# Modulated GLA, HGRN and mLSTM token mixer with feed-forward block

A Trainium2 kernel in Tile, and a series of changes to it. Each change is traced through the code, then its result is given.

The kernel works on 2048 tokens in four quarters of 512. At the start `ada` loads slices of `w_ada` into tiles that borrow slots of pool `m1` by tag, sums them against `cond` either in an accumulator `acc` on VectorE or directly on the PE, and writes the modulation columns `mod` and `A1`. `h_stats` and `h_k` normalize and modulate each quarter, and `inproj` multiplies the high and low F32R parts of the operands in three passes and stores the projections in DRAM tiles, while `pump` interleaves the recurrent work of `block_pass` and `mix`. After that `outproj`, `f1`, `f2` and `final` run per quarter. Tile orders everything by data dependencies and by slots, which are taken at a tile's first write and freed after its last access.

## The inputs

The reference program's inputs, by name, type and shape:

~~~text
x: float32 [1, 2048, 1024]
c: float32 [1, 1024]
w_ada: float32 [1, 1024, 6144]
b_ada: float32 [1, 6144]
norm_mix: float32 [1, 1024]
norm_mlp: float32 [1, 1024]
w_in: float32 [1, 1024, 3736]
gla_w_gate: float32 [1, 16, 192]
gla_b_gate: float32 [1, 192]
gla_norm: float32 [1, 64]
hgrn_lb_logits: float32 [1, 384]
hgrn_norm: float32 [1, 64]
mlstm_conv: float32 [1, 4, 512]
mlstm_gate_b: float32 [1, 8]
mlstm_norm: float32 [1, 256]
w_out: float32 [1, 1024, 1024]
w_ff1: float32 [1, 1024, 4096]
w_ff2: float32 [1, 4096, 1024]
final_norm: float32 [1024]
~~~

## The kernel

This version passes the check below. Parts that the changes do not touch are left out, as marked.

~~~python
import numpy as np
from contextlib import ExitStack
import concourse.bass as bass
from concourse import mybir
F32 = mybir.dt.float32
F32R = mybir.dt.float32r
AF = mybir.ActivationFunctionType
ALU = mybir.AluOpType
AX = mybir.AxisListType
PSUM = bass.MemoryType.PSUM
DRAM = bass.MemoryType.DRAM
P = 128
S = 2048
D = 1024
KT = D // P
TQ = 512
NQ = S // TQ
EPS = 1e-6
NEG = -1e30
GW, HW_, MW = 384, 384, 256
OFF = {}
_o = 0
for _n, _w in (("gq", 192), ("gk", 192), ("gv", 384), ("glow", 16), ("gout", 384),
               ("hq", 384), ("hf", 384), ("hi", 384), ("hout", 384),
               ("mqk", 512), ("mv", 256), ("mi", 4), ("mf", 4), ("mout", 256)):
    OFF[_n] = (_o, _w)
    _o += _w
D_IN = _o
GROUPS = [("f", (("hf", 0, 384),)),
          ("q", (("glow", 0, 16), ("mi", 0, 4), ("mf", 0, 4), ("hq", 0, 384))),
          ("conv", (("mqk", 0, 512),)),
          ("hout", (("hout", 0, 384),)),
          ("gout", (("gout", 0, 384),)),
          ("m", (("mout", 0, 256), ("mv", 0, 256))),
          ("gqk", (("gq", 0, 192), ("gk", 0, 192))),
          ("hi", (("hi", 0, 384),)),
          ("gv", (("gv", 0, 384),))]
GN = [sum(e - b for _, b, e in g) for _, g in GROUPS]
class _K:
    pass
def _chain(gens):
    for g in gens:
        yield from g
def _layout(inp):
    f = lambda n: np.asarray(inp[n])
    a = {}
    x = f("x")[0]
    xt = x.T
    a["xq"] = xt.reshape(KT, P, NQ, TQ).transpose(2, 0, 1, 3)
    a["wada"] = f("w_ada")[0].reshape(KT, P, 6, 4, 256).transpose(2, 3, 1, 0, 4)
    w_in = f("w_in")[0]
    for g, (_, names) in enumerate(GROUPS):
        cols = np.concatenate([w_in[:, OFF[n][0] + b:OFF[n][0] + e] for n, b, e in names], axis=1)
        a[f"wg{g}"] = cols.reshape(KT, P, GN[g]).transpose(1, 0, 2)
    a["wo"] = f("w_out")[0].reshape(KT, P, KT, P).transpose(2, 1, 0, 3)
    a["w1"] = f("w_ff1")[0].reshape(KT, P, 32, P).transpose(2, 1, 0, 3)
    a["w2"] = f("w_ff2")[0].reshape(8, 4, P, 4, 2, P).transpose(0, 3, 2, 4, 1, 5)
    col = lambda v: np.asarray(v).reshape(-1, P).T
    gains = np.concatenate([np.tile(f("gla_norm")[0], 6), np.tile(f("hgrn_norm")[0], 6),
                            f("mlstm_norm")[0]])
    conv = f("mlstm_conv")[0].reshape(4, 4, P).transpose(2, 1, 0).reshape(P, 16)
    a["pc"] = np.concatenate([col(f("c")[0]), col(f("b_ada")[0]), col(f("norm_mix")[0]),
                              col(f("norm_mlp")[0]), col(f("final_norm")), col(gains), conv], axis=1)
    a["lbr"] = f("hgrn_lb_logits")
    a["gateb"] = f("mlstm_gate_b")[0].reshape(2, 4).T
    a["wgate"] = np.concatenate([f("gla_w_gate")[0], f("gla_b_gate")], axis=0)
    a = {k: np.ascontiguousarray(v) for k, v in a.items()}
    j = np.arange(P)
    cst = np.zeros((P, 652), np.float32)
    cst[:, 0:128] = np.eye(P)
    cst[:, 128:256] = 1.0
    cst[:, 256:264] = (j[:, None] // 16 == np.arange(8)[None, :])
    cst[:, 264:392] = np.where(j[:, None] <= j[None, :], 0.0, NEG)
    for pr in range(2):
# ... lines 75 to 78 left out
PC_C, PC_B, PC_NM, PC_NF, PC_FN, PC_G, PC_CV = 0, 8, 56, 64, 72, 80, 88
def trunk(ctx, tc, I, out, stage=9):
    nc = tc.nc
    V, A, G, T = nc.vector, nc.scalar, nc.gpsimd, nc.tensor
    dma = nc.sync.dma_start
    dma_m = G.dma_start
    dma_s = G.dma_start
    pool = lambda name, bufs=1, **k: ctx.enter_context(tc.tile_pool(name=name, bufs=bufs, **k))
# ... lines 87 to 91 left out
    mpool = lambda name, bufs: mpx.enter_context(tc.tile_pool(name=name, bufs=bufs, side="right"))
    m1 = mpool("m1", 1)
    wp = pool("wp")
    ipool = ipx.enter_context(tc.tile_pool(name="ip", bufs=1))
    cst = cp.tile([P, 652], F32, name="cst")
    dma(out=cst, in_=I["cst"])
    ident = cst[:, 0:128]
    ones = cst[:, 128:256]
    bmask = cst[:, 256:264]
    cmask = cst[:, 264:392]
    pc = cp.tile([P, 104], F32, name="pc")
    dma(out=pc, in_=I["pc"])
    gateb = cp.tile([4, 2], F32, name="gateb")
    dma(out=gateb, in_=I["gateb"])
    wgate = cp.tile([17, 192], F32, name="wgate")
    dma(out=wgate, in_=I["wgate"])
    mod = cp.tile([P, 48], F32, name="mod")
    A1 = cp.tile([P, 16], F32, name="A1")
    cond = cp.tile([P, 8], F32, name="cond")
    epsb = cp.tile([P, 1], F32, name="epsb")
    V.memset(epsb, EPS)
    R = _K()
    R.zq = [dp.tile([TQ, 3, 576], F32, name=f"zq{q}") for q in range(NQ)]
    R.zv = [dp.tile([TQ, 1024], F32, name=f"zv{q}") for q in range(NQ)]
    R.zg = [dp.tile([TQ, 1024], F32, name=f"zg{q}") for q in range(NQ)]
    R.zm = [dp.tile([4, P, TQ], F32, name=f"zm{q}") for q in range(NQ)]
    gm = [cp.tile([P, 2, 128], F32, name=f"gm{i}") for i in range(NQ)]
    for t_ in gm:
        V.memset(t_, 0.0)
    def ahead():
        return tc.high_priority(offset=AHEAD)
    def mm(ps, l, r, start, stop):
        T.matmul(out=ps, lhsT=l, rhs=r, start=start, stop=stop)
    def ln_exp(after):
        with tc.issue_after(after.ins):
            p_ = A.preload_act_table_set("natural_log_exp_and_others")
        return tc.issue_after(p_.ins)
    def split(hi, lo, src):
        A.copy(out=hi, in_=src)
        V.tensor_tensor(out=lo, in0=src, in1=hi.bitcast(F32), op=ALU.subtract)
    def weights(src, n):
        with ahead():
            raw = wp.tile([P, 1024], F32, tag="raw", name="raw", bufs=2)
            r = raw[:, 0:n]
            dma(out=r, in_=src)
            wt = wp.tile([P, 2, 1024], F32R, tag="wt", name="wt", bufs=3)
            split(wt[:, 0, 0:n], wt[:, 1, 0:n], r)
        return wt[:, :, 0:n]
    def ring():
        return wp.tile([P, 2, TQ], F32R, tag="ht", name="ht", bufs=10)
    def m5(shape=(P, TQ)):
        return wp.tile(list(shape), F32, tag="m5", name="m5", bufs=4)
    def stat(tag, bufs):
        return wp.tile([P, TQ], F32, tag=tag, name=tag, bufs=bufs)
    def modulate(hi, lo, src, rs, a_, b_):
        V.scalar_tensor_tensor(out=src, in0=src, scalar=a_, in1=rs, op0=ALU.mult, op1=ALU.mult)
        A.activation(out=hi, in_=src, func=AF.Identity, bias=b_)
        V.scalar_tensor_tensor(out=lo, in0=src, scalar=b_, in1=hi.bitcast(F32), op0=ALU.add, op1=ALU.subtract)
    def sq_acc(sm, src, first):
        if first:
            return A.activation(out=sm, in_=src, func=AF.Square)
        sq = m5()
        last = A.activation(out=sq, in_=src, func=AF.Square)
        V.scalar_tensor_tensor(out=sm, in0=sm, scalar=EPS / 7 * KT, in1=sq, op0=ALU.add, op1=ALU.add)
        return last
    def newton(x, y, t, scale):
        V.tensor_scalar(out=x, in0=x, scalar1=scale, scalar2=EPS, op0=ALU.mult, op1=ALU.add)
        V.tensor_tensor(out=t, in0=y, in1=y, op=ALU.mult)
        V.scalar_tensor_tensor(out=t, in0=t, scalar=-0.5, in1=x, op0=ALU.mult, op1=ALU.mult)
        V.scalar_tensor_tensor(out=y, in0=t, scalar=1.5, in1=y, op0=ALU.add, op1=ALU.mult)
    def rstd(dst, sm, last):
        ps = psd.tile([P, 512], F32, tag="psd", name="ps_ms")
        mm(ps, ones, sm, True, True)
        with ln_exp(last):
            A.activation(out=dst, in_=ps, func=AF.Ln, scale=1.0 / D)
            A.activation(out=dst, in_=dst, func=AF.Exp, scale=-0.5)
        V.tensor_tensor(out=sm, in0=dst, in1=dst, op=ALU.mult)
        V.scalar_tensor_tensor(out=sm, in0=ps, scalar=-0.5 / D, in1=sm, op0=ALU.mult, op1=ALU.mult)
        V.scalar_tensor_tensor(out=dst, in0=sm, scalar=1.5, in1=dst, op0=ALU.add, op1=ALU.mult)
    ada_tags = ["blk", "zt"]
    def ada(m, c, on_pe=False):
        ws = []
        for k in range(0, KT, 2):
            ada_tags.append(ada_tags.pop(0))
            t = m1.tile([P, 2, 256], F32, tag=ada_tags[-1], name="ada_w", bufs=3 if ada_tags[-1] in ("blk", "zt") else 1)
            dma(out=t, in_=I["wada"][m, c, :, k:k + 2, :])
            ws.append(t)
        w = lambda k: ws[k // 2][:, k % 2, :]
        psc = psm.tile([P, 512], F32, tag="psm", name="ps_ada")
        if on_pe:
            for j in range(2):
                for k in range(KT):
                    mm(psc[:, j:j + 1], w(k)[:, 128 * j:128 * j + 128], cond[:, k:k + 1], k == 0, k == KT - 1)
        else:
            acc = m1.tile([P, 256], F32, tag="prod", name="ada_acc")
            V.tensor_scalar(out=acc, in0=w(0), scalar1=cond[:, 0:1], scalar2=None, op0=ALU.mult)
            for k in range(1, KT):
                V.scalar_tensor_tensor(out=acc, in0=w(k), scalar=cond[:, k:k + 1], in1=acc,
                                       op0=ALU.mult, op1=ALU.add)
            yield
            for j in range(2):
                mm(psc[:, j:j + 1], acc[:, 128 * j:128 * j + 128], ones[:, 0:1], True, True)
        o = 8 * m + 2 * c
        V.tensor_tensor(out=mod[:, o:o + 2], in0=psc[:, 0:2], in1=pc[:, PC_B + o:PC_B + o + 2], op=ALU.add)
        if m in (1, 4):
            oa, on = (0, PC_NM) if m == 1 else (8, PC_NF)
            V.scalar_tensor_tensor(out=A1[:, oa + 2 * c:oa + 2 * c + 2], in0=mod[:, o:o + 2], scalar=1.0,
                                   in1=pc[:, on + 2 * c:on + 2 * c + 2], op0=ALU.add, op1=ALU.mult)
        yield
    A.activation(out=cond, in_=pc[:, PC_C:PC_C + 8], func=AF.Sigmoid)
    V.tensor_tensor(out=cond, in0=cond, in1=pc[:, PC_C:PC_C + 8], op=ALU.mult)
    R.sd = [dp.tile([TQ, 576], F32, name=f"sd{q}") for q in range(NQ)]
    R.al = [dp.tile([4, 4, 128], F32, name=f"al{q}") for q in range(NQ)]
    R.zx = [dp.tile([P, KT, TQ], F32, name=f"zx{q}") for q in range(NQ)]
    SH = m1.tile([P, 3, 128], F32, name="SH")
    SG3 = m1.tile([P, 256], F32, name="SG3")
    SG4 = m1.tile([P, 128], F32, name="SG4")
    SC = m1.tile([P, 2, 130], F32, name="SC")
    zero = m1.tile([P, 384], F32R, name="zero")
    vaug = m1.tile([P, 4, 65], F32, name="vaug")
    mcar = m1.tile([4, 1], F32, name="mcar")
    Sd = m1.tile([P, 784], F32, name="Sd")
    for t_ in (SH, SG3, SG4, SC, mcar, Sd):
        G.memset(t_, 0.0)
    G.memset(vaug, 1.0)
    A.activation(out=zero, in_=cst[:, 0:384], func=AF.Copy, scale=0.0)
    def block_pass(q, s):
        c0 = (lambda g: 96 * g + 48 * s) if s < 2 else (lambda g: 384 + 48 * g)
        t = []
        for i in range(3):
            t.append(m1.tile([P, 16, 48], F32, tag="blk", name="blk", bufs=3))
            for g in range(4):
                src = R.zq[q][:, i, c0(g):c0(g) + 48].rearrange("(b t) c -> b t c", t=16)
                dma_m(out=t[i][32 * g:32 * g + 32], in_=src)
        prod = m1.tile([P, 16, 48], F32, tag="prod", name="prod")
        sdt = Sd
        s49 = sdt.rearrange("p (j x) -> p j x", x=49)
        yield
        for d in range(16):
            n = 16 - d
            if d:
                V.tensor_tensor(out=t[1][:, 0:n, :], in0=t[1][:, 0:n, :], in1=t[2][:, d:16, :], op=ALU.mult)
            V.tensor_tensor(out=prod[:, 0:n, :], in0=t[1][:, 0:n, :], in1=t[0][:, d:16, :], op=ALU.mult)
            V.tensor_reduce(out=s49[:, 0:n, d:d + 33:16],
                            in_=prod[:, 0:n, :].rearrange("p j (u c) -> p j u c", c=16),
                            op=ALU.add, axis=AX.X)
            yield 0.15 * n + 0.2
        s48 = sdt[:, 0:768].rearrange("p (j x) -> p j x", x=48)
        for g in range(4):
            o = (6 * g + 3 * s) * 16 if s < 2 else 384 + 48 * g
            dma_m(out=R.sd[q][:, o:o + 48].rearrange("(b j) x -> b j x", j=16), in_=s48[32 * g:32 * g + 32])
        yield
    def gates(q):
        g = gm[q]
        li, y = g[:, 0, :], g[:, 1, :]
        w = lambda n, c=128: m1.tile([P, c], F32, tag="g_" + n, name="g_" + n)
        al, mt, b, be, lf, sm = w("al"), w("mt", 129), w("b"), w("be"), w("lf"), w("sm", 6)
        last = A.activation(out=al, in_=y, func=AF.Abs)
        V.tensor_scalar(out=lf, in0=y, scalar1=0.0, scalar2=None, op0=ALU.min)
        with ln_exp(last):
            A.activation(out=al, in_=al, func=AF.Exp, scale=-1.0)
            last = A.activation(out=al, in_=al, func=AF.Ln, bias=1.0)
        V.tensor_tensor(out=lf, in0=lf, in1=al, op=ALU.subtract)
        V.tensor_tensor_scan(out=b, data0=ones, data1=lf, initial=0.0, op0=ALU.mult, op1=ALU.add)
        V.memset(mt, 0.0)
        for n in range(4):
            r = slice(32 * n, 32 * n + 4)
            V.tensor_copy(out=mt[r, 0:1], in_=mcar if n == 0 else mt[32 * n - 32:32 * n - 28, 128:129])
            V.tensor_tensor_scan(out=mt[r, 1:129], data0=lf[r, :], data1=li[r, :], initial=mt[r, 0:1],
                                 op0=ALU.add, op1=ALU.max)
        V.tensor_copy(out=mcar, in_=mt[96:100, 128:129])
        yield
# ... lines 264 to 267 left out
        ps = psm.tile([P, 512], F32, tag="psm", name="ps_g")
        tr = lambda i, t: T.transpose(out=ps[:, 128 * i:128 * i + 128], in_=t, identity=ident)
        tr(0, be)
        V.tensor_tensor(out=sm[:, 0:1], in0=b[:, 127:128], in1=mt[:, 128:129], op=ALU.subtract)
        V.tensor_tensor(out=sm[:, 1:2], in0=sm[:, 0:1], in1=mt[:, 0:1], op=ALU.add)
        with ln_exp(last):
            A.activation(out=al, in_=al, func=AF.Exp, bias=mt[:, 0:1])
            A.activation(out=b, in_=mt[:, 1:129], func=AF.Exp, scale=-1.0)
# ... lines 276 to 282 left out
        gT = m1.tile([P, 4, 4, 4], F32, tag="gT", name="gT", bufs=2)
        V.tensor_copy(out=gT, in_=ps.rearrange("p (i n x) -> p i n x", i=4, n=4)[:, :, :, 0:4])
        ps = psm.tile([P, 512], F32, tag="psm", name="ps_sc")
        for pr in range(2):
            mm(ps[:, 4 * pr:4 * pr + 4], cst[:, 392 + 128 * pr:520 + 128 * pr], sm[:, 2:6], True, True)
        sc = m1.tile([P, 2, 4], F32, tag="sc", name="sc", bufs=2)
        V.tensor_copy(out=sc, in_=ps[:, 0:8].rearrange("p (a c) -> p a c", a=2))
        R.gT, R.sc = gT, sc
        yield
    rows = lambda n: slice(128 * n, 128 * n + 128)
    def load_zt(q, n, L):
        L.zt = []
        for i in range(3):
            t = m1.tile([P, 576], F32, tag="zt", name="zt", bufs=3)
            dma_m(out=t, in_=R.zq[q][rows(n), i])
            L.zt.append(t)
    def load_v(q, n, L):
        L.v = m1.tile([P, 1024], F32, tag="v", name="v")
        dma_m(out=L.v, in_=R.zv[q][rows(n)])
    def load_qk(q, n, L):
        L.qk = m1.tile([P, 4, 128], F32, tag="mqk", name="mqk_t")
        dma_m(out=L.qk, in_=R.zm[q].rearrange("c p t -> p c t")[:, :, rows(n)])
    def load_al(q, n, L):
        L.al = m1.tile([P, 4, 128], F32, tag="alb", name="alb")
        dma_m(out=L.al, in_=R.al[q][n][None].to_broadcast([P, 4, 128]))
    def load_sd(q, n, L):
        L.sd = m1.tile([P, 576], F32, tag="sdt", name="sdt")
        dma_m(out=L.sd, in_=R.sd[q][rows(n)])
    def load_g(q, n, L):
        L.g = m1.tile([P, 1024], F32, tag="gate", name="gate")
        dma_m(out=L.g, in_=R.zg[q][rows(n)])
    def chunk(q, n, L, N):
        nxt = (lambda f: f(q, n + 1, N)) if N else (lambda f: None)
        pt = lambda nm: psm.tile([P, 512], F32, tag="psm", name=nm)
        X = m1.tile([P, 15, 128], F32, tag="X", name="X")
        cs = (0, 128, 256, 384, 448)
        for b4 in range(4):
            ps = pt("ps_t")
            ns = min(4, 15 - 4 * b4)
            for j in range(ns):
                i, ct = divmod(4 * b4 + j, 5)
                T.transpose(out=ps[:, 128 * j:128 * j + 128], in_=L.zt[i][:, cs[ct]:cs[ct] + 128], identity=ident)
            A.copy(out=X[:, 4 * b4:4 * b4 + ns, :], in_=ps[:, 0:128 * ns].rearrange("p (a c) -> p a c", c=128))
            yield
        Q, K, F = X[:, 0:5, :], X[:, 5:10, :], X[:, 10:15, :]
        Tt = m1.tile([P, 640], F32, tag="Tt", name="Tt")
        bl = lambda t, L_: t.rearrange("p a (n h l) -> p (a n) h l", h=2, l=L_)
        V.tensor_tensor(out=Q, in0=Q, in1=F, op=ALU.mult)
        Tl = F.rearrange("p a t -> p (a t)")
        off = 0
        for L_ in (1, 2, 4, 8):
# ... lines 334 to 338 left out
            V.tensor_tensor(out=Kv[:, :, 0, :], in0=Kv[:, :, 0, :],
                            in1=t2[:, :, 1:2].to_broadcast([P, nb, L_]), op=ALU.mult)
            Tn = Tt[:, off:off + nb]
            V.tensor_tensor(out=Tn, in0=t2[:, :, 0], in1=t2[:, :, 1], op=ALU.mult)
            Tl = Tn
# ... lines 344 to 348 left out
        Q128 = m1.tile([P, 5, 128], F32, tag="Q128", name="Q128")
        K128 = m1.tile([P, 5, 128], F32, tag="K128", name="K128")
        t16 = Tl.rearrange("p (n h) -> p n h", h=2)
        Qv, Kv, Q32v = bl(Q, 16), bl(K, 16), bl(Q32, 16)
        K16 = m1.tile([P, 20, 16], F32, tag="K16", name="K16")
        K64 = m1.tile([P, 5, 64], F32, tag="K64", name="K64")
        Q64 = m1.tile([P, 5, 64], F32, tag="Q64", name="Q64")
# ... lines 356 to 359 left out
        V.tensor_tensor(out=Kv[:, :, 0, :], in0=Kv[:, :, 0, :],
                        in1=t16[:, :, 1:2].to_broadcast([P, 20, 16]), op=ALU.mult)
        T32 = Tt[:, off:off + 20].rearrange("p (a c) -> p a c", c=4)
        V.tensor_tensor(out=Tt[:, off:off + 20], in0=t16[:, :, 0], in1=t16[:, :, 1], op=ALU.mult)
        off += 20
        T64 = Tt[:, off:off + 10].rearrange("p (a c) -> p a c", c=2)
        T128 = Tt[:, off + 10:off + 15]
        t32 = Tt[:, off - 20:off].rearrange("p (n h) -> p n h", h=2)
        V.tensor_tensor(out=Tt[:, off:off + 10], in0=t32[:, :, 0], in1=t32[:, :, 1], op=ALU.mult)
        V.tensor_tensor(out=T128, in0=T64[:, :, 0], in1=T64[:, :, 1], op=ALU.mult)
        yield
        sc_ = lambda o, i, t, w: V.tensor_tensor(out=o, in0=i, in1=t.to_broadcast([P, 5, w]), op=ALU.mult)
        sc_(K64[:, :, 0:32], K[:, :, 0:32], T32[:, :, 1:2], 32)
        sc_(Q64[:, :, 32:64], Q32[:, :, 96:128], T32[:, :, 2:3], 32)
        A.copy(out=K64[:, :, 32:64], in_=K[:, :, 32:64])
        A.copy(out=Q64[:, :, 0:32], in_=Q32[:, :, 64:96])
        sc_(K128[:, :, 64:96], K[:, :, 64:96], T32[:, :, 3:4], 32)
        sc_(Q128[:, :, 32:64], Q32[:, :, 32:64], T32[:, :, 0:1], 32)
        A.copy(out=K128[:, :, 96:128], in_=K[:, :, 96:128])
        last = A.copy(out=Q128[:, :, 0:32], in_=Q32[:, :, 0:32])
        sc_(K128[:, :, 0:64], K64, T64[:, :, 1:2], 64)
        sc_(Q128[:, :, 64:128], Q64, T64[:, :, 0:1], 64)
        yield
        gT = [R.gT[:, i, n, :] for i in range(4)]
# ... lines 384 to 402 left out
        kw = m1.tile([P, 4, 64], F32, tag="sq", name="kw")
# ... lines 404 to 406 left out
        dsum = m1.tile([P, 12, 16], F32, tag="dsum", name="dsum")
# ... lines 408 to 411 left out
        td = m1.tile([P, 12, 8, 16], F32, tag="tm", name="td")
# ... lines 413 to 418 left out
        hi_ = m1.tile([P, 4, 65], F32, tag="hi_", name="hi_")
# ... lines 420 to 437 left out
        st = m1.tile([P, 56], F32, tag="st40", name="st40")
# ... lines 439 to 448 left out
        sq = m1.tile([P, 6, 64], F32, tag="sq", name="sq")
# ... lines 450 to 478 left out
        ku = m1.tile([P, 640], F32, tag="ku", name="ku")
# ... lines 480 to 498 left out
        sq = m1.tile([P, 6, 64], F32, tag="sq", name="sq")
# ... lines 500 to 520 left out
        sq = m1.tile([P, 6, 64], F32, tag="sq", name="sq")
# ... lines 522 to 530 left out
    def chunk_out(q, n, L):
        pt = lambda nm: psm.tile([P, 512], F32, tag="psm", name=nm)
        poh, pog, h_, rs = L.parts
        hv = lambda t, o, k: t[:, o:o + 64 * k].rearrange("p (h c) -> p h c", c=64)
        mx = m1.tile([P, 1024], F32, tag="tm", name="mx")
# ... lines 536 to 557 left out
    def both(a, b):
        its = [a, b]
        while its:
            for g in list(its):
                try:
                    yield next(g)
                except StopIteration:
                    its.remove(g)
    def mix(q):
        Ls = [_K() for _ in range(4)]
        for f in (load_zt, load_qk, load_v):
            f(q, 0, Ls[0])
        yield from gates(q)
        load_al(q, 0, Ls[0])
        load_sd(q, 0, Ls[0])
        tail = iter(())
        for n in range(4):
            yield from both(chunk(q, n, Ls[n], Ls[n + 1] if n < 3 else None), tail)
            tail = chunk_out(q, n, Ls[n])
        yield from tail
    PASSES = ((0, 0), (0, 1), (1, 0))
    hist = cp.tile([P, 4, 3], F32, name="hist")
    V.memset(hist, 0.0)
    lb = ipool.tile([P, 2, 384], F32, name="lb")
    glT = ipool.tile([17, TQ], F32, name="glT")
    V.memset(glT, 1.0)
    def lower_bound():
        lbw = m1.tile([P, 384], F32, tag="prod", name="lbw")
        dma(out=lbw, in_=I["lbr"].to_broadcast([P, 384]))
        V.tensor_tensor(out=lbw, in0=lbw, in1=lbw, op=ALU.subtract)
        A.activation(out=lbw, in_=lbw, func=AF.Exp)
        V.reciprocal(out=lb[:, 1, :], in_=lbw)
        V.tensor_tensor(out=lbw, in0=lbw, in1=lb[:, 1, :], op=ALU.mult)
        V.tensor_tensor(out=lb[:, 0, :], in0=lbw, in1=lbw, op=ALU.subtract)
        V.tensor_scalar(out=lb[:, 1, :], in0=lb[:, 0, :], scalar1=-1.0, scalar2=1.0, op0=ALU.mult, op1=ALU.add)
    def load_x(q, k):
        xk = m5()
        dma(out=xk, in_=I["xq"][q, k])
        return xk
    def h_stats(xs):
        sm = stat("sm", 2)
        for k in range(KT):
            last = sq_acc(sm, xs(k), k == 0)
        rs = stat("rs", 1)
        rstd(rs, sm, last)
        return rs
    def h_k(k, xk, rs):
        ht = ring()
        modulate(ht[:, 0], ht[:, 1], xk, rs, A1[:, k:k + 1], mod[:, k:k + 1])
        return ht
    def inproj(q, hts, nxt):
        zq, zv, zg = R.zq[q], R.zv[q], R.zg[q]
        st_ = lambda n, tag="st", bufs=3: ipool.tile([P, n], F32, tag=tag, name=tag, bufs=bufs)
        def silu(out, src):
            A.activation(out=out, in_=src, func=AF.Sigmoid)
            V.tensor_tensor(out=out, in0=src, in1=out, op=ALU.mult)
# ... lines 614 to 666 left out
        def part(g, c0, n, ps, kk):
            kind = GROUPS[g][0]
            w = weights(I[f"wg{g}"][:, 2 * kk:2 * kk + 2, c0:c0 + n], 2 * n).rearrange("p a (k n) -> p a k n", k=2)
            for ti in range(len(ps)):
                for k2 in range(2):
                    k = 2 * kk + k2
                    t = slice(128 * ti, 128 * ti + 128)
                    for i, (a, b) in enumerate(PASSES):
# ... lines 675 to 677 left out
                        else:
                            mm(ps[ti][:, :n], hts[k][:, a, t], w[:, b, k2, :], first, fin)
                if kk == 3:
                    with ahead():
                        evac(kind, ti + c0 // 128, ps[ti], n)
                if q:
                    pump(6 * n / 2400, RATE[0])
        banks = lambda n, pl=psd, tag="psd": [pl.tile([P, 512], F32, tag=tag, name="ps_ip") for _ in range(n)]
        work = [[(g, 0, GN[g], 4, psd, "psd")] for g in range(len(GROUPS))]
        if q == 0:
            work[0].append((2, 0, 384, 3, psm, "psm"))
            work[2] = [(2, 384, 128, 1, psd, "psd")]
        for g, items in enumerate(work):
            last = g == len(GROUPS) - 1 and q < NQ - 1
            if last:
                rs = nxt.pop()
            pss = [banks(nb, pl, tag) for _, _, _, nb, pl, tag in items]
            for kk in range(4):
                if last and kk == 1:
                    nxt.extend([h_k(k, load_x(q + 1, k), rs) for k in range(2)])
                for it, ps in zip(items, pss):
                    part(it[0], it[1], it[2], ps, kk)
                if g == 3 and kk == 0 and q < NQ - 1:
                    nxt.append(h_stats(lambda k: load_x(q + 1, k)))
                yield
            if GROUPS[g][0] == "q":
                gla_gate(q)
        if last:
            nxt.extend([h_k(k, load_x(q + 1, k), rs) for k in range(2, KT)])
    def gate_in(q, ti, sm):
        r = slice(32 * ti, 32 * ti + 4)
        ps = psm.tile([P, 512], F32, tag="psm", name="ps_gt")
        T.transpose(out=ps[0:16, 0:128], in_=sm[:, 0:16], identity=ident)
        T.transpose(out=ps[0:4, 128:256], in_=sm[:, 16:20], identity=ident)
        T.transpose(out=ps[0:4, 256:384], in_=sm[:, 20:24], identity=ident)
        A.copy(out=glT[0:16, 128 * ti:128 * ti + 128], in_=ps[0:16, 0:128])
        for i in range(2):
            V.tensor_scalar(out=gm[q][r, i, :], in0=ps[0:4, 128 + 128 * i:256 + 128 * i],
                            scalar1=gateb[:, i:i + 1], scalar2=None, op0=ALU.add)
    def gla_gate(q):
        ga = [ipool.tile([P, 2, 192], F32, tag="st", name="ga", bufs=3) for _ in range(2)]
        gn = [ipool.tile([P, 2, 192], F32, tag="cvr", name="gn", bufs=2) for _ in range(2)]
        for tp in range(2):
            ps = psm.tile([P, 512], F32, tag="psm", name="ps_gl")
            for ti in range(2):
                t = 2 * tp + ti
                mm(ps[:, 192 * ti:192 * ti + 192], glT[:, 128 * t:128 * t + 128], wgate, True, True)
            pv = ps[:, 0:384].rearrange("p (a c) -> p a c", a=2)
            last = A.activation(out=ga[tp], in_=pv, func=AF.Abs)
            V.tensor_scalar(out=gn[tp], in0=pv, scalar1=0.0, scalar2=None, op0=ALU.min)
        with ln_exp(last):
            for tp in range(2):
                A.activation(out=ga[tp], in_=ga[tp], func=AF.Exp, scale=-1.0)
# ... lines 731 to 736 left out
    R.x1 = [dp.tile([P, KT, TQ], F32, name=f"x1{q}") for q in range(NQ)]
    def outproj_in(q):
        mt = []
        for c in range(KT):
            raw = m5()
            dma(out=raw, in_=R.zx[q][:, c, :])
            mt.append(ring())
            split(mt[c][:, 0], mt[c][:, 1], raw)
        return mt
    def outproj(q, mt, rate):
        sm = stat("sm", 2)
        for dt in range(KT):
            xr = load_x(q, dt)
            w = weights(I["wo"][dt].rearrange("p c n -> p (c n)"), 1024)
            ps = psd.tile([P, 512], F32, tag="psd", name="ps_op")
            for c in range(KT):
                for i, (a, b) in enumerate(PASSES):
                    mm(ps, w[:, b, 128 * c:128 * c + 128], mt[c][:, a], c == 0 and i == 0, c == KT - 1 and i == 2)
                if c % 2:
                    pump(1.3, rate)
            with ahead():
                V.scalar_tensor_tensor(out=xr, in0=ps, scalar=mod[:, 16 + dt:17 + dt], in1=xr,
                                       op0=ALU.mult, op1=ALU.add)
                last = sq_acc(sm, xr, dt == 0)
                dma(out=R.x1[q][:, dt, :], in_=xr)
        return sm, last
    def ffn_in(q, sm, last):
        rs = stat("rs", 1)
        rstd(rs, sm, last)
        h2 = []
        for k in range(KT):
            t = m5()
            dma(out=t, in_=R.x1[q][:, k, :])
            h2.append(ring())
            modulate(h2[k][:, 0], h2[k][:, 1], t, rs, A1[:, 8 + k:9 + k], mod[:, 24 + k:25 + k])
        return h2
    def f1(fp, h2, ft):
        w = weights(I["w1"][ft].rearrange("p c n -> p (c n)"), 1024)
        hd = fp.tile([P, 2, TQ], F32R, tag="hd", name="hd", bufs=5)
        ps = psd.tile([P, 512], F32, tag="psd", name="ps_f1")
        for k in range(KT):
            for i, (a, b) in enumerate(PASSES):
                mm(ps, w[:, b, 128 * k:128 * k + 128], h2[k][:, a], k == 0 and i == 0, k == KT - 1 and i == 2)
            if k % 2:
                pump(1.3, RATE[1])
        with ahead():
            r = m5()
            A.activation(out=r, in_=ps, func=AF.Relu)
# ... lines 785 to 788 left out
    def f2(fp, hds, b, acc, sm, hook=None):
        rate = RATE[1] if hook is None else 0.0
        for dp_ in range(4):
            w = weights(I["w2"][b, dp_].rearrange("p d f n -> p (d f n)"), 1024)
            for d in range(2):
                dt = 2 * dp_ + d
                ps = psd.tile([P, 512], F32, tag="psd", name="ps_f2")
                for f in range(4):
                    for i, (a, c) in enumerate(PASSES):
                        o = 512 * d + 128 * f
                        mm(ps, w[:, c, o:o + 128], hds[f][:, a, :], f == 0 and i == 0, f == 3 and i == 2)
                    if f % 2:
                        pump(1.3, rate)
                with ahead():
                    V.scalar_tensor_tensor(out=acc[:, dt, :], in0=ps, scalar=mod[:, 40 + dt:41 + dt],
                                           in1=acc[:, dt, :], op0=ALU.mult, op1=ALU.add)
                    if b == 7:
                        last = sq_acc(sm, acc[:, dt, :], dt == 0)
                if hook and dt == 0:
                    hook()
        return last if b == 7 else None
    def final(q, acc, sm, last):
        rs = stat("rs", 1)
        rstd(rs, sm, last)
        for dt in range(KT):
            V.scalar_tensor_tensor(out=acc[:, dt, :], in0=acc[:, dt, :],
                                   scalar=pc[:, PC_FN + dt:PC_FN + dt + 1], in1=rs,
                                   op0=ALU.mult, op1=ALU.mult)
            if dt % 4 == 3:
                dma(out=out[q, :, dt - 3:dt + 1, :], in_=acc[:, dt - 3:dt + 1, :])
    prog = _K()
    prog.ready, prog.blocks, prog.mixed, prog.nb, prog.nm = 0, 0, 0, 0, 0
    def all_blocks():
        for q in range(NQ):
            for s_ in range(3):
                for c in block_pass(q, s_):
                    prog.nb += 1
                    yield c
            prog.blocks = q + 1
    def all_mixes():
        for q in range(NQ):
            for c in mix(q):
                prog.nm += 1
                yield c
            prog.mixed = q + 1
    bg_, mg = all_blocks(), all_mixes()
    credit = [0.0]
    NB, NM = 54, 110
    def step():
        can_b = prog.blocks < prog.ready
        can_m = prog.mixed < prog.blocks
        if can_b and can_m:
            can_m = (prog.nb - NB) / NB >= prog.nm / NM
        g = mg if can_m else bg_ if can_b else None
        if g is None:
            return 1e9
        c = next(g, None)
        return 0.8 if c is None else c
    def pump(us, rate):
        credit[0] = min(credit[0] + us * rate, 8.0)
        while credit[0] > 0:
            credit[0] -= step()
            if credit[0] < -1e6:
                credit[0] = 0.0
    def finish(q):
        while prog.mixed <= q:
            step()
    xs = []
    for tag, n in (("X", 3), ("tm", 3), ("v", 2)):
        t = m1.tile([P, n, TQ], F32, tag=tag, name="x0")
        for i in range(n):
            dma(out=t[:, i, :], in_=I["xq"][0, len(xs)])
            xs.append(t[:, i, :])
    rs = h_stats(lambda k: xs[k])
    hts = []
    ada_tags[:] = ["blk", "zt", "mqk", "alb", "sdt", "Q128", "K128", "ku", "Tt"] + ["blk", "zt"] * 2
    def start(c):
        g1 = ada(1, c)
        next(g1)
        for _ in _chain((ada(0, c, True), g1)):
            pass
    start(0)
    bg = [ada(m, c) for m in (2, 4, 3, 5) for c in range(4)]
    bg = _chain(bg)
    for q in range(NQ):
        nxt = []
        it = inproj(q, hts, nxt)
        n = 0
        while True:
            if q == 0 and n < 4:
                hts += [h_k(k, xs[k], rs) for k in (2 * n, 2 * n + 1)]
                if n == 2:
                    lower_bound()
            elif q == 0:
                next(bg, None)
            if next(it, it) is it:
                break
            if q == 0 and n < 3:
                start(n + 1)
            elif n == 3:
                ada_tags[:] = ["blk", "zt"]
            n += 1
        if q == 0:
            for _ in bg:
                pass
        hts = nxt
        prog.ready = q + 1
        if stage == 1:
            return R
    ipx.close()
    fp = ctx.enter_context(tc.tile_pool(name="fp", bufs=1))
    finish(0)
    sm = outproj(0, outproj_in(0), RATE[1])
    h2 = ffn_in(0, *sm)
    for q in range(NQ):
        acc = fp.tile([P, KT, TQ], F32, tag="acc", name="acc")
        for k in range(0, KT, 4):
            dma(out=acc[:, k:k + 4, :], in_=R.x1[q][:, k:k + 4, :])
        hds = [f1(fp, h2, ft) for ft in range(4)]
        for b in range(7):
            nh = [f1(fp, h2, 4 * b + 4)]
            f2(fp, hds, b, acc, None)
            nh += [f1(fp, h2, 4 * b + 4 + i) for i in range(1, 4)]
            hds = nh
        nx = []
        hook = None
        if q < NQ - 1:
            finish(q + 1)
            sm1 = outproj(q + 1, outproj_in(q + 1), RATE[2])
            hook = lambda: nx.append(ffn_in(q + 1, *sm1))
        sm = stat("sm", 2)
        last = f2(fp, hds, 7, acc, sm, hook)
        final(q, acc, sm, last)
        if nx:
            h2 = nx[0]
    mpx.close()
    return R
RATE = (0.6, 0.42, 0.2)
AHEAD = 60
_OUT_SHAPE = (4, P, KT, TQ)
def kernel(**inputs):
    import concourse.bacc as _bacc
    import concourse.tile as _tile
    from concourse.bass_utils import run_bass_kernel_spmd as _run
    nc = _bacc.Bacc("TRN2", target_bir_lowering=False, num_devices=1)
    arrays = _layout(inputs)
    I = {n: nc.dram_tensor(n, a.shape, mybir.dt.from_np(a.dtype), kind="ExternalInput").ap()
         for n, a in arrays.items()}
    out = nc.dram_tensor("out", _OUT_SHAPE, F32, kind="ExternalOutput").ap()
    with _tile.TileContext(nc) as tc:
        with ExitStack() as ctx:
            trunk(ctx, tc, I, out)
    r = _run(nc, [arrays], core_ids=[0])
    o = r.results[0]["out"]
    return np.ascontiguousarray(o.transpose(0, 3, 2, 1).reshape(1, S, D))
~~~

## The check

Each version is built for the chip and then run in the instruction-level simulator with its race detector on. The run must end, and the outputs must be finite and agree with the reference within bounds. A version can fail by a data race (a PSUM bank conflict among them), a semaphore race, a deadlock, NaN or inf, wrong values, a read of memory that it has not written, or a refusal by the build. The simulator fills memory that was never written with NaN and refuses most reads of bytes that still belong to an earlier tile. Tile gives a tile its slot at its first write; tiles of one tag take their slots in the order in which the code first writes them, while other ready work may be reordered; a deadlock over slots is found when the kernel is built.

## Change 1, to the kernel above

~~~diff
--- before.py
+++ after.py
@@ -47,7 +47,7 @@
     x = f("x")[0]
     xt = x.T
     a["xq"] = xt.reshape(KT, P, NQ, TQ).transpose(2, 0, 1, 3)
-    a["wada"] = f("w_ada")[0].reshape(KT, P, 6, 4, 256).transpose(2, 3, 1, 0, 4)
+    a["wada"] = f("w_ada")[0].reshape(KT, P, 6, 2, 512).transpose(2, 3, 1, 0, 4)
     w_in = f("w_in")[0]
     for g, (_, names) in enumerate(GROUPS):
         cols = np.concatenate([w_in[:, OFF[n][0] + b:OFF[n][0] + e] for n, b, e in names], axis=1)
@@ -168,35 +168,40 @@
         V.tensor_tensor(out=sm, in0=dst, in1=dst, op=ALU.mult)
         V.scalar_tensor_tensor(out=sm, in0=ps, scalar=-0.5 / D, in1=sm, op0=ALU.mult, op1=ALU.mult)
         V.scalar_tensor_tensor(out=dst, in0=sm, scalar=1.5, in1=dst, op0=ALU.add, op1=ALU.mult)
-    ada_tags = ["blk", "zt"]
-    def ada(m, c, on_pe=False):
+    ada_tags, acc_tags = [], ["prod", "sdt", "alb"]
+    def ada(m, o, n, on_pe=False, first=False):
+        h, o_ = divmod(o, 512)
+        kn = 512 // n
         ws = []
-        for k in range(0, KT, 2):
+        for k in range(0, KT, kn):
             ada_tags.append(ada_tags.pop(0))
-            t = m1.tile([P, 2, 256], F32, tag=ada_tags[-1], name="ada_w", bufs=3 if ada_tags[-1] in ("blk", "zt") else 1)
-            dma(out=t, in_=I["wada"][m, c, :, k:k + 2, :])
+            t = m1.tile([P, kn, n], F32, tag=ada_tags[-1], name="ada_w", bufs=3 if ada_tags[-1] in ("blk", "zt") else 1)
+            dma(out=t, in_=I["wada"][m, h, :, k:k + kn, o_:o_ + n])
             ws.append(t)
-        w = lambda k: ws[k // 2][:, k % 2, :]
+        w = lambda k: ws[k // kn][:, k % kn, :]
         psc = psm.tile([P, 512], F32, tag="psm", name="ps_ada")
+        nt = n // P
         if on_pe:
-            for j in range(2):
+            for j in range(nt):
                 for k in range(KT):
                     mm(psc[:, j:j + 1], w(k)[:, 128 * j:128 * j + 128], cond[:, k:k + 1], k == 0, k == KT - 1)
         else:
-            acc = m1.tile([P, 256], F32, tag="prod", name="ada_acc")
+            acc_tags.append(acc_tags.pop(0))
+            acc = m1.tile([P, 512], F32, tag=acc_tags[-1], name="ada_acc")[:, 0:n]
             V.tensor_scalar(out=acc, in0=w(0), scalar1=cond[:, 0:1], scalar2=None, op0=ALU.mult)
             for k in range(1, KT):
                 V.scalar_tensor_tensor(out=acc, in0=w(k), scalar=cond[:, k:k + 1], in1=acc,
                                        op0=ALU.mult, op1=ALU.add)
             yield
-            for j in range(2):
-                mm(psc[:, j:j + 1], acc[:, 128 * j:128 * j + 128], ones[:, 0:1], True, True)
-        o = 8 * m + 2 * c
-        V.tensor_tensor(out=mod[:, o:o + 2], in0=psc[:, 0:2], in1=pc[:, PC_B + o:PC_B + o + 2], op=ALU.add)
+            with tc.high_priority(offset=500):
+                for j in range(nt):
+                    mm(psc[:, j:j + 1], acc[:, 128 * j:128 * j + 128], ones[:, 0:1], True, True)
+        d = 8 * m + o // P
+        V.tensor_tensor(out=mod[:, d:d + nt], in0=psc[:, 0:nt], in1=pc[:, PC_B + d:PC_B + d + nt], op=ALU.add)
         if m in (1, 4):
-            oa, on = (0, PC_NM) if m == 1 else (8, PC_NF)
-            V.scalar_tensor_tensor(out=A1[:, oa + 2 * c:oa + 2 * c + 2], in0=mod[:, o:o + 2], scalar=1.0,
-                                   in1=pc[:, on + 2 * c:on + 2 * c + 2], op0=ALU.add, op1=ALU.mult)
+            oa, on = (o // P, PC_NM + o // P) if m == 1 else (8 + o // P, PC_NF + o // P)
+            V.scalar_tensor_tensor(out=A1[:, oa:oa + nt], in0=mod[:, d:d + nt], scalar=1.0,
+                                   in1=pc[:, on:on + nt], op0=ALU.add, op1=ALU.mult)
         yield
     A.activation(out=cond, in_=pc[:, PC_C:PC_C + 8], func=AF.Sigmoid)
     V.tensor_tensor(out=cond, in0=cond, in1=pc[:, PC_C:PC_C + 8], op=ALU.mult)
@@ -862,13 +867,13 @@
     rs = h_stats(lambda k: xs[k])
     hts = []
     ada_tags[:] = ["blk", "zt", "mqk", "alb", "sdt", "Q128", "K128", "ku", "Tt"] + ["blk", "zt"] * 2
-    def start(c):
-        g1 = ada(1, c)
+    def start(o, n, on_pe=True):
+        g1 = ada(1, o, n)
         next(g1)
-        for _ in _chain((ada(0, c, True), g1)):
+        for _ in _chain((ada(0, o, n, on_pe), g1)):
             pass
-    start(0)
-    bg = [ada(m, c) for m in (2, 4, 3, 5) for c in range(4)]
+    start(0, 256)
+    bg = [ada(m, o, 512) for m in (2, 4, 3, 5) for o in (0, 512)]
     bg = _chain(bg)
     for q in range(NQ):
         nxt = []
@@ -879,14 +884,16 @@
                 hts += [h_k(k, xs[k], rs) for k in (2 * n, 2 * n + 1)]
                 if n == 2:
                     lower_bound()
-            elif q == 0:
+            elif q == 0 and n % 2 == 0:
                 next(bg, None)
             if next(it, it) is it:
                 break
-            if q == 0 and n < 3:
-                start(n + 1)
+            if q == 0 and n == 0:
+                start(256, 256, False)
+            elif q == 0 and n == 1:
+                start(512, 512, False)
             elif n == 3:
-                ada_tags[:] = ["blk", "zt"]
+                ada_tags[:], acc_tags[:] = ["blk", "zt"], ["prod"]
             n += 1
         if q == 0:
             for _ in bg:
~~~

The change widens most `ada` calls to 512 columns, rotates `acc` over `prod`, `sdt` and `alb`, raises the priority of the column-sum matmuls, and moves the `start` and `bg` calls. Two things are to be checked: whether every column of `A1` and `mod` is written before the `h_k` that reads it, and whether the slot each `acc` takes can be freed before that `acc` is first written.

`h_k` reads `A1[:, k:k + 1]` and `mod[:, k:k + 1]` for `k` in `(2 * n, 2 * n + 1)`. `start(0, 256)` writes columns 0 and 1 ahead of the loop, `start(256, 256, False)` at `n == 0` writes 2 and 3, and `start(512, 512, False)` at `n == 1` writes 4 to 7. Each stands before its reader, so the columns hold.

`ada_tags` has 13 entries. The first two `start` calls draw 8 each, and `g1` of the third draws 8. Its `ada(0, 512, 512, False)` begins at 24 mod 13 = 11 and draws `blk`, `zt`, `blk`, `zt`, `mqk`, `alb`, `sdt`, `Q128`, which puts `ws[6]` in `sdt`. Its `acc` is the fifth from `acc_tags`: `prod`, `sdt`, `alb`, `prod`, `sdt`.

`sdt` has one slot, and the DMA into `ws[6]` precedes `acc` in the code. The `V.tensor_scalar` that first writes `acc` needs that slot. The slot is freed only after the step `k` = 6, which reads `ws[6]` and also `in1=acc`. Each waits for the other, a deadlock.

Verdict: it deadlocks.

Result: the version deadlocked.

~~~text
DeadlockException: Deadlock detected!
Tile cvr_663 (needed by I-664, InstTensorCopy from kernel.py::621) is waiting for a slot of tag 'cvr' (without tag= or offset=, a tile's tag is its name) of pool 'ip' (bufs=2); all of that tag's slots are held by cvr_627, cvr_645.
Tile g_mt_7580 (needed by I-7592, InstMemset from kernel.py::261) is waiting for a slot of tag 'g_mt' (without tag= or offset=, a tile's tag is its name) of pool 'm1' (bufs=1); all of that tag's slots are held by g_mt_3489.
Tile ada_acc_455 (needed by I-456, InstTensorScalarPtr from kernel.py::191) is waiting for a slot of tag 'sdt' of pool 'm1' (bufs=1); all of that tag's slots are held by ada_w_450.
Tile lbw_483 (needed by I-484, InstDMACopy from kernel.py::591) is waiting for a slot of tag 'prod' of pool 'm1' (bufs=1); all of that tag's slots are held by ada_acc_429.
[cut]
~~~

## Change 2, to the kernel above

~~~diff
--- before.py
+++ after.py
@@ -47,7 +47,7 @@
     x = f("x")[0]
     xt = x.T
     a["xq"] = xt.reshape(KT, P, NQ, TQ).transpose(2, 0, 1, 3)
-    a["wada"] = f("w_ada")[0].reshape(KT, P, 6, 4, 256).transpose(2, 3, 1, 0, 4)
+    a["wada"] = f("w_ada")[0].reshape(KT, P, 6, 2, 512).transpose(2, 3, 1, 0, 4)
     w_in = f("w_in")[0]
     for g, (_, names) in enumerate(GROUPS):
         cols = np.concatenate([w_in[:, OFF[n][0] + b:OFF[n][0] + e] for n, b, e in names], axis=1)
@@ -168,35 +168,38 @@
         V.tensor_tensor(out=sm, in0=dst, in1=dst, op=ALU.mult)
         V.scalar_tensor_tensor(out=sm, in0=ps, scalar=-0.5 / D, in1=sm, op0=ALU.mult, op1=ALU.mult)
         V.scalar_tensor_tensor(out=dst, in0=sm, scalar=1.5, in1=dst, op0=ALU.add, op1=ALU.mult)
-    ada_tags = ["blk", "zt"]
-    def ada(m, c, on_pe=False):
+    ada_tags = []
+    def ada(m, o, n, on_pe=False):
+        h, o_ = divmod(o, 512)
+        kn = 512 // n
         ws = []
-        for k in range(0, KT, 2):
+        for k in range(0, KT, kn):
             ada_tags.append(ada_tags.pop(0))
-            t = m1.tile([P, 2, 256], F32, tag=ada_tags[-1], name="ada_w", bufs=3 if ada_tags[-1] in ("blk", "zt") else 1)
-            dma(out=t, in_=I["wada"][m, c, :, k:k + 2, :])
+            t = m1.tile([P, kn, n], F32, tag=ada_tags[-1], name="ada_w", bufs=3 if ada_tags[-1] in ("blk", "zt") else 1)
+            dma(out=t, in_=I["wada"][m, h, :, k:k + kn, o_:o_ + n])
             ws.append(t)
-        w = lambda k: ws[k // 2][:, k % 2, :]
+        w = lambda k: ws[k // kn][:, k % kn, :]
         psc = psm.tile([P, 512], F32, tag="psm", name="ps_ada")
+        nt = n // P
         if on_pe:
-            for j in range(2):
+            for j in range(nt):
                 for k in range(KT):
                     mm(psc[:, j:j + 1], w(k)[:, 128 * j:128 * j + 128], cond[:, k:k + 1], k == 0, k == KT - 1)
         else:
-            acc = m1.tile([P, 256], F32, tag="prod", name="ada_acc")
+            acc = m1.tile([P, 512], F32, tag="prod", name="ada_acc")[:, 0:n]
             V.tensor_scalar(out=acc, in0=w(0), scalar1=cond[:, 0:1], scalar2=None, op0=ALU.mult)
             for k in range(1, KT):
                 V.scalar_tensor_tensor(out=acc, in0=w(k), scalar=cond[:, k:k + 1], in1=acc,
                                        op0=ALU.mult, op1=ALU.add)
             yield
-            for j in range(2):
+            for j in range(nt):
                 mm(psc[:, j:j + 1], acc[:, 128 * j:128 * j + 128], ones[:, 0:1], True, True)
-        o = 8 * m + 2 * c
-        V.tensor_tensor(out=mod[:, o:o + 2], in0=psc[:, 0:2], in1=pc[:, PC_B + o:PC_B + o + 2], op=ALU.add)
+        d = 8 * m + o // P
+        V.tensor_tensor(out=mod[:, d:d + nt], in0=psc[:, 0:nt], in1=pc[:, PC_B + d:PC_B + d + nt], op=ALU.add)
         if m in (1, 4):
-            oa, on = (0, PC_NM) if m == 1 else (8, PC_NF)
-            V.scalar_tensor_tensor(out=A1[:, oa + 2 * c:oa + 2 * c + 2], in0=mod[:, o:o + 2], scalar=1.0,
-                                   in1=pc[:, on + 2 * c:on + 2 * c + 2], op0=ALU.add, op1=ALU.mult)
+            oa, on = (o // P, PC_NM + o // P) if m == 1 else (8 + o // P, PC_NF + o // P)
+            V.scalar_tensor_tensor(out=A1[:, oa:oa + nt], in0=mod[:, d:d + nt], scalar=1.0,
+                                   in1=pc[:, on:on + nt], op0=ALU.add, op1=ALU.mult)
         yield
     A.activation(out=cond, in_=pc[:, PC_C:PC_C + 8], func=AF.Sigmoid)
     V.tensor_tensor(out=cond, in0=cond, in1=pc[:, PC_C:PC_C + 8], op=ALU.mult)
@@ -862,13 +865,14 @@
     rs = h_stats(lambda k: xs[k])
     hts = []
     ada_tags[:] = ["blk", "zt", "mqk", "alb", "sdt", "Q128", "K128", "ku", "Tt"] + ["blk", "zt"] * 2
-    def start(c):
-        g1 = ada(1, c)
+    def start(o, n, on_pe=True):
+        g1 = ada(1, o, n)
         next(g1)
-        for _ in _chain((ada(0, c, True), g1)):
+        g0 = ada(0, o, n, on_pe)
+        for _ in _chain((g0, g1) if on_pe else (g1, g0)):
             pass
-    start(0)
-    bg = [ada(m, c) for m in (2, 4, 3, 5) for c in range(4)]
+    start(0, 256)
+    bg = [ada(m, o, 512) for m in (2, 4, 3, 5) for o in (0, 512)]
     bg = _chain(bg)
     for q in range(NQ):
         nxt = []
@@ -879,12 +883,13 @@
                 hts += [h_k(k, xs[k], rs) for k in (2 * n, 2 * n + 1)]
                 if n == 2:
                     lower_bound()
-            elif q == 0:
+            elif q == 0 and n % 2 == 0:
                 next(bg, None)
             if next(it, it) is it:
                 break
-            if q == 0 and n < 3:
-                start(n + 1)
+            if q == 0 and n == 0:
+                start(256, 256)
+                start(512, 512, False)
             elif n == 3:
                 ada_tags[:] = ["blk", "zt"]
             n += 1
~~~

The change lets `ada` handle 256 or 512 columns, issues the last two `start` calls together after the first `inproj` step, and finishes `g1` before `g0` when `on_pe` is false. Two things are to be checked: whether each `acc` in `prod` can be released before the next is written, and whether the new `wada` layout and slices give every `mod` column its own weights.

With `on_pe` true, `g0` sums on the PE and has no `acc`. In `start(512, 512, False)` the chain is `(g1, g0)`, and the generator `g0` runs nothing until `g1` is exhausted. The matmuls that read `g1`'s `acc` therefore stand before the `V.tensor_scalar` that first writes `g0`'s `acc`. `lbw` follows at `n == 2`, and the chained `bg` calls follow from `n` = 4. Every tenant of `prod` has its last reader before the next first write. A `bg` call draws four `blk` tiles on three slots; the fourth waits for the reader of `ws[0]`, which does not need the fourth.

`reshape(KT, P, 6, 2, 512)` puts weight column `m` * 1024 + `h` * 512 + `o_` at `[m, h, :, k, o_]`. `divmod(o, 512)` gives (0, 0), (0, 256) and (1, 0) for the offsets 0, 256 and 512, so a slice starts at column `o` of its `m`. `d = 8 * m + o // P` names the same block of 128. With `kn` 2 or 1, `ws[k // kn][:, k % kn, :]` is row block `k`, paired with `cond[:, k:k + 1]`.

Verdict: it passes the check.

Result: the version passed the check.

## Change 3, on top of change 2

~~~diff
--- before.py
+++ after.py
@@ -868,8 +868,7 @@
     def start(o, n, on_pe=True):
         g1 = ada(1, o, n)
         next(g1)
-        g0 = ada(0, o, n, on_pe)
-        for _ in _chain((g0, g1) if on_pe else (g1, g0)):
+        for _ in _chain((ada(0, o, n, on_pe), g1)):
             pass
     start(0, 256)
     bg = [ada(m, o, 512) for m in (2, 4, 3, 5) for o in (0, 512)]
~~~

The change makes `start` always run `ada(0, ...)` to its end between the two halves of `g1`, also when `on_pe` is false. Two things are to be checked: whether `g1`'s `acc` in `prod` can be released before `g0`'s `acc` needs the slot, and whether the two `psc` tiles of tag `psm` can be first written in code order.

In `start(512, 512, False)`, `next(g1)` sums eight weight tiles into an `acc` in `prod` and stops at `yield`, with its matmuls still ahead. The chain then runs `ada(0, 512, 512, False)`, which takes the `else` branch too and first writes an `acc` of its own in `prod`. The tag has one slot. It is freed by `g1`'s matmuls on `acc[:, 128 * j:128 * j + 128]`, which stand in the code after all of `g0`.

Both calls also own a `psc` of tag `psm`. `g1` makes its tile first, but a slot is given at the first write, and the first writes are the matmuls. In code order `g0`'s `psc` is written first, and Tile keeps that order whatever the number of free slots.

The circle closes: `g0`'s `acc` waits for the `prod` slot of `g1`'s `acc`; that slot waits for `g1`'s matmuls; their `psc` must follow `g0`'s `psc`; and `g0`'s `psc` is first written by matmuls that read `g0`'s `acc`. The build ends in a deadlock.

Verdict: it deadlocks.

Result: the version deadlocked.

~~~text
DeadlockException: Deadlock detected!
Tile cvr_668 (needed by I-669, InstTensorCopy from kernel.py::619) is waiting for a slot of tag 'cvr' (without tag= or offset=, a tile's tag is its name) of pool 'ip' (bufs=2); all of that tag's slots are held by cvr_632, cvr_650.
Tile g_mt_7585 (needed by I-7597, InstMemset from kernel.py::259) is waiting for a slot of tag 'g_mt' (without tag= or offset=, a tile's tag is its name) of pool 'm1' (bufs=1); all of that tag's slots are held by g_mt_3494.
Tile ada_acc_400 (needed by I-401, InstTensorScalarPtr from kernel.py::190) is waiting for a slot of tag 'prod' of pool 'm1' (bufs=1); all of that tag's slots are held by ada_acc_374.
[cut]
~~~

## Change 4, on top of change 2

~~~diff
--- before.py
+++ after.py
@@ -168,8 +168,8 @@
         V.tensor_tensor(out=sm, in0=dst, in1=dst, op=ALU.mult)
         V.scalar_tensor_tensor(out=sm, in0=ps, scalar=-0.5 / D, in1=sm, op0=ALU.mult, op1=ALU.mult)
         V.scalar_tensor_tensor(out=dst, in0=sm, scalar=1.5, in1=dst, op0=ALU.add, op1=ALU.mult)
-    ada_tags = []
-    def ada(m, o, n, on_pe=False):
+    ada_tags, acc_tags = [], ["prod", "sdt", "alb"]
+    def ada(m, o, n, on_pe=False, first=False):
         h, o_ = divmod(o, 512)
         kn = 512 // n
         ws = []
@@ -186,14 +186,16 @@
                 for k in range(KT):
                     mm(psc[:, j:j + 1], w(k)[:, 128 * j:128 * j + 128], cond[:, k:k + 1], k == 0, k == KT - 1)
         else:
-            acc = m1.tile([P, 512], F32, tag="prod", name="ada_acc")[:, 0:n]
+            acc_tags.append(acc_tags.pop(0))
+            acc = m1.tile([P, 512], F32, tag=acc_tags[-1], name="ada_acc")[:, 0:n]
             V.tensor_scalar(out=acc, in0=w(0), scalar1=cond[:, 0:1], scalar2=None, op0=ALU.mult)
             for k in range(1, KT):
                 V.scalar_tensor_tensor(out=acc, in0=w(k), scalar=cond[:, k:k + 1], in1=acc,
                                        op0=ALU.mult, op1=ALU.add)
             yield
-            for j in range(nt):
-                mm(psc[:, j:j + 1], acc[:, 128 * j:128 * j + 128], ones[:, 0:1], True, True)
+            with tc.high_priority(offset=500):
+                for j in range(nt):
+                    mm(psc[:, j:j + 1], acc[:, 128 * j:128 * j + 128], ones[:, 0:1], True, True)
         d = 8 * m + o // P
         V.tensor_tensor(out=mod[:, d:d + nt], in0=psc[:, 0:nt], in1=pc[:, PC_B + d:PC_B + d + nt], op=ALU.add)
         if m in (1, 4):
@@ -864,11 +866,11 @@
             xs.append(t[:, i, :])
     rs = h_stats(lambda k: xs[k])
     hts = []
-    ada_tags[:] = ["blk", "zt", "mqk", "alb", "sdt", "Q128", "K128", "ku", "Tt"] + ["blk", "zt"] * 2
+    ada_tags[:] = ["blk", "zt", "mqk", "Q128", "K128", "ku", "Tt", "gate"] + ["blk", "zt"] * 2
     def start(o, n, on_pe=True):
-        g1 = ada(1, o, n)
+        g1 = ada(1, o, n, first=o == 0)
         next(g1)
-        g0 = ada(0, o, n, on_pe)
+        g0 = ada(0, o, n, on_pe, o == 0)
         for _ in _chain((g0, g1) if on_pe else (g1, g0)):
             pass
     start(0, 256)
@@ -888,10 +890,11 @@
             if next(it, it) is it:
                 break
             if q == 0 and n == 0:
-                start(256, 256)
+                start(256, 256, False)
+            elif q == 0 and n == 1:
                 start(512, 512, False)
             elif n == 3:
-                ada_tags[:] = ["blk", "zt"]
+                ada_tags[:], acc_tags[:] = ["blk", "zt"], ["prod"]
             n += 1
         if q == 0:
             for _ in bg:
~~~

The change rotates `acc` over `prod`, `sdt` and `alb`, swaps `sdt` and `alb` for `gate` in `ada_tags`, raises the column-sum matmuls' priority, and spreads the `start` calls over two steps. Two things are to be checked: whether no `acc` shares a single-slot tag with a weight tile its own sum still needs, and whether `A1` and `mod` are written before each `h_k` reads them.

`ada_tags` now holds `blk`, `zt`, `mqk`, `Q128`, `K128`, `ku`, `Tt`, `gate` and two more pairs of `blk` and `zt`. The accumulators take `prod`, `sdt`, `alb`, `prod`, `sdt` over the three `start` calls. The two sets share no tag, so no `acc` waits for a tile of its own `ws`. With `on_pe` false the chain `(g1, g0)` puts the matmuls on one `acc` before the next call begins; `start(0, 256)` has one `acc`, whose matmuls come before that call ends. `prod` and `sdt` are thus released before their second use, and `prod` again before `lbw` at `n == 2`. From `n == 3` the accumulators use `prod` alone and the weights `blk` and `zt`, again disjoint.

`start(0, 256)` writes columns 0 and 1 of `A1` and `mod` before the loop. The call at `n == 0` writes 2 and 3, and the one at `n == 1` writes 4 to 7. `h_k` reads columns 0 and 1, 2 and 3, 4 and 5, 6 and 7 at `n` = 0 to 3. Each writer stands before its reader, and Tile makes the read wait for the write. `tc.high_priority(offset=500)` removes no such dependency.

Verdict: it passes the check.

Result: the version passed the check.

## Change 5, on top of change 4

~~~diff
--- before.py
+++ after.py
@@ -193,9 +193,8 @@
                 V.scalar_tensor_tensor(out=acc, in0=w(k), scalar=cond[:, k:k + 1], in1=acc,
                                        op0=ALU.mult, op1=ALU.add)
             yield
-            with tc.high_priority(offset=500):
-                for j in range(nt):
-                    mm(psc[:, j:j + 1], acc[:, 128 * j:128 * j + 128], ones[:, 0:1], True, True)
+            for j in range(nt):
+                mm(psc[:, j:j + 1], acc[:, 128 * j:128 * j + 128], ones[:, 0:1], True, True)
         d = 8 * m + o // P
         V.tensor_tensor(out=mod[:, d:d + nt], in0=psc[:, 0:nt], in1=pc[:, PC_B + d:PC_B + d + nt], op=ALU.add)
         if m in (1, 4):
~~~

The change removes the `tc.high_priority(offset=500)` block around the matmuls that sum `acc` over partitions, leaving them at ordinary priority. Two things are to be checked: whether the order in which `acc` and `psc` slots are taken and released stays free of a cycle without the raised priority, and whether `mod` and `A1` remain ordered after these matmuls by data dependencies alone.

The accumulators of the `start` calls take `prod`, `sdt`, `alb`, `prod`, `sdt`, and none of these tags is in `ada_tags`. An `acc` is released by its own `nt` matmuls, and these need the finished `acc` and a `psm` slot. First writes in `psm` follow code order at any priority. With `on_pe` false all of `g1` precedes `g0`. With `on_pe` true `g0`'s matmuls read only `ws` and `cond`, so `g1`'s matmuls behind them wait for nothing that waits for `g1`. A `psc` is freed by the `V.tensor_tensor` that follows its matmuls and reads `psc[:, 0:nt]`. The three `psm` tiles of `work[0]` stay held through `kk == 3`, but the kernel above runs its `start` calls beside them as well. No wait leads back to the tile that holds the slot.

That `V.tensor_tensor` reads what the matmuls wrote and writes `mod[:, d:d + nt]`. The `V.scalar_tensor_tensor` into `A1` reads that slice, and `modulate` in `h_k` reads both. Tile tracks each as a read after a write, independent of priority. The `bg` columns follow the same path, and `for _ in bg` drains them before quarter 1, ahead of every `outproj` and `f2`. The order of values stays as the code states it.

Verdict: it passes the check.

Result: the version passed the check.

## Change 6, on top of change 4

~~~diff
--- before.py
+++ after.py
@@ -186,8 +186,7 @@
                 for k in range(KT):
                     mm(psc[:, j:j + 1], w(k)[:, 128 * j:128 * j + 128], cond[:, k:k + 1], k == 0, k == KT - 1)
         else:
-            acc_tags.append(acc_tags.pop(0))
-            acc = m1.tile([P, 512], F32, tag=acc_tags[-1], name="ada_acc")[:, 0:n]
+            acc = m1.tile([P, 512], F32, tag="prod", name="ada_acc")[:, 0:n]
             V.tensor_scalar(out=acc, in0=w(0), scalar1=cond[:, 0:1], scalar2=None, op0=ALU.mult)
             for k in range(1, KT):
                 V.scalar_tensor_tensor(out=acc, in0=w(k), scalar=cond[:, k:k + 1], in1=acc,
~~~

The change puts every `acc` of `ada` in tag `prod` again and no longer rotates `acc_tags`. Two things are to be checked: whether in `start` with `on_pe` false the matmuls reading `g1`'s `acc` can run before `g0`'s `acc` is first written, and whether `lbw` and the `bg` accumulators can take `prod` in code order without a cycle.

In `start(256, 256, False)` and `start(512, 512, False)`, `next(g1)` fills an `acc` in `prod`, and the chain is `(g1, g0)`. `g1` resumes first and issues the matmuls that read its `acc`, into a `psc` whose first write also precedes that of `g0`'s `psc`. Only then does `g0` begin and reach its `V.tensor_scalar`. The matmuls need nothing of `g0`, so they run and free the slot. In `start(0, 256)` `g0` is on the PE and has no `acc`.

Through quarter 0 the tenants of `prod` in code order are one `acc` from the first `start`, two from each of the others, `lbw` at `n == 2`, and eight from `bg` from `n` = 4. `lower_bound` stands after every `start`, and its last use of `lbw` is the subtraction into `lb[:, 0, :]`. `bg` is a chain, so one `ada` ends, its matmuls included, before the next starts. During quarter 0 `if q:` keeps `pump` off, so no `prod` of `block_pass` comes between. Each of the 14 tenants is released by work that stands before the next first write.

Verdict: it passes the check.

Result: the version passed the check.

## Change 7, on top of change 4

~~~diff
--- before.py
+++ after.py
@@ -866,11 +866,11 @@
             xs.append(t[:, i, :])
     rs = h_stats(lambda k: xs[k])
     hts = []
-    ada_tags[:] = ["blk", "zt", "mqk", "Q128", "K128", "ku", "Tt", "gate"] + ["blk", "zt"] * 2
+    ada_tags[:] = ["blk", "zt", "mqk", "alb", "sdt", "Q128", "K128", "ku", "Tt"] + ["blk", "zt"] * 2
     def start(o, n, on_pe=True):
-        g1 = ada(1, o, n, first=o == 0)
+        g1 = ada(1, o, n)
         next(g1)
-        g0 = ada(0, o, n, on_pe, o == 0)
+        g0 = ada(0, o, n, on_pe)
         for _ in _chain((g0, g1) if on_pe else (g1, g0)):
             pass
     start(0, 256)
@@ -890,11 +890,10 @@
             if next(it, it) is it:
                 break
             if q == 0 and n == 0:
-                start(256, 256, False)
-            elif q == 0 and n == 1:
+                start(256, 256)
                 start(512, 512, False)
             elif n == 3:
-                ada_tags[:], acc_tags[:] = ["blk", "zt"], ["prod"]
+                ada_tags[:] = ["blk", "zt"]
             n += 1
         if q == 0:
             for _ in bg:
~~~

The change returns `alb` and `sdt` to `ada_tags` in place of `gate`, issues the last two `start` calls together with the 256-column one on the PE, and no longer resets `acc_tags`. Two things are to be checked: whether the `bg` accumulators in `sdt` and `alb` are released before `mix` loads those tags, and whether each `acc` takes a slot that none of its own call's `ws` tiles holds.

`acc_tags` is no longer reset, so after four accumulators in the `start` calls the eight `bg` calls take `sdt`, `alb` and `prod` in turn. The last of their matmuls are issued before `prog.ready = q + 1`, and `step` runs no `mix` before that. `load_sd` and `load_al` therefore come later in the code and find those tags released.

`ada_tags` has 13 entries, and the first two `start` calls draw 8 each. `g1` of `start(512, 512, False)` begins at 16 mod 13 = 3 and draws `alb`, `sdt`, `Q128`, `K128`, `ku`, `Tt`, `blk`, `zt`, so `ws[0]` lies in `alb`. The two earlier `g0` calls run on the PE and draw no accumulator tag, which makes this `acc` the third after `prod` and `sdt`: it is `alb` too.

`alb` has one slot. The DMA into `ws[0]` comes first in the code and holds it. The first write of `acc` is the `V.tensor_scalar` with `in0=w(0)`, which is also the only reader of `ws[0]`. It needs the slot free before it starts, and the slot is freed only after it ends. The instruction waits for itself, a deadlock.

Verdict: it deadlocks.

Result: the version deadlocked.

~~~text
DeadlockException: Deadlock detected!
Tile cvr_668 (needed by I-669, InstTensorCopy from kernel.py::621) is waiting for a slot of tag 'cvr' (without tag= or offset=, a tile's tag is its name) of pool 'ip' (bufs=2); all of that tag's slots are held by cvr_632, cvr_650.
Tile g_mt_7585 (needed by I-7597, InstMemset from kernel.py::261) is waiting for a slot of tag 'g_mt' (without tag= or offset=, a tile's tag is its name) of pool 'm1' (bufs=1); all of that tag's slots are held by g_mt_3494.
Tile ada_acc_374 (needed by I-375, InstTensorScalarPtr from kernel.py::191) is waiting for a slot of tag 'alb' of pool 'm1' (bufs=1); all of that tag's slots are held by ada_w_357.
Tile ada_w_401 (needed by I-402, InstDMACopy from kernel.py::179) is waiting for a slot of tag 'sdt' of pool 'm1' (bufs=1); all of that tag's slots are held by ada_w_359.
[cut]
~~~
